# A change to a kernel

A Trainium2 kernel in raw Bass. Each change is traced through the code before it is run; then its result is given, and at the end why.

## The inputs

From the reference program:

~~~python
D_MODEL = 1024
BATCH = 1
SEQ = 256
DEPTH = 2
HEAD_DIM = 64
EPS = 1e-6
DA_HEADS = 4
DA_QK = HEAD_DIM
DA_V = 2 * HEAD_DIM
DA_WIDTH = DA_HEADS * DA_V
Q_BLOCK = 128
ROPE_THETA = 500000.0
ROT_DIM = HEAD_DIM // 4
SC_WIDTH = 256
SC_GROUPS = 4
CONV_W = 3
GLA_HEADS = 4
GLA_DK = 32
GLA_DV = 64
GLA_KW = GLA_HEADS * GLA_DK
GLA_VW = GLA_HEADS * GLA_DV
GLA_GATE_RANK = 16
GLA_GATE_TEMP = 16.0
GLA_CHUNK = 64
MIX_WIDTH = DA_WIDTH + SC_WIDTH + GLA_VW
IN_SIZES = (DA_HEADS * 2 * DA_QK, DA_HEADS * 2 * DA_QK, DA_WIDTH,
            SC_WIDTH, SC_WIDTH, SC_WIDTH,
            GLA_KW, GLA_KW, GLA_VW, GLA_VW, GLA_GATE_RANK)
IN_WIDTH = 3088
PEER_HEADS = 8
PEER_NKEYS = 128
PEER_EXPERTS = PEER_NKEYS * PEER_NKEYS
PEER_HALF = 128
PEER_QDIM = 2 * PEER_HALF
PEER_TOPK = 16
PEER_TOKEN_BLOCK = 128
N_MIXERS = 2
N_ATTN_LAYERS = (DEPTH + 1) // 2
N_RET_LAYERS = DEPTH // 2
NORM_EPS = 1e-6
N_NORMS = 6
D_FF = 2816
DILATED_GROUPS = ((128, 1), (512, 4), (2048, 16))
H_A = 16
def setup_inputs(seed=0):
    out = dict(first_inputs(seed))
    for name, value in second_inputs(seed + 1).items():
        if name != "x":
            out[name + "_2"] = value
    return out
def setup_inputs(seed=0):
    import zlib
    import numpy as np
    out = dict(_drawn_inputs(seed))
    spreads = {}
    factors = {'gla_norm': 3.687, 'norm_ffn': 3.923}
    for name, (base, spread) in spreads.items():
        noise = np.random.default_rng([zlib.crc32(name.encode()), seed]).standard_normal(out[name].shape)
        drawn = base * np.exp(spread * noise) if base else spread * noise
        out[name] = __import__('jax').numpy.asarray(drawn.astype(out[name].dtype))
    for name, factor in factors.items():
        out[name] = (out[name] * factor).astype(out[name].dtype)
    return out
~~~

## The kernel

This version passes the check below. Parts that the changes do not touch are left out, as marked.

~~~python
import concourse.bass as bass
from concourse import mybir
from concourse.alu_op_type import AluOpType as ALU
from contextlib import ExitStack, contextmanager
import math
import numpy as np
f32 = mybir.dt.float32
u32 = mybir.dt.uint32
i32 = mybir.dt.int32
ACT = mybir.ActivationFunctionType
AX = mybir.AxisListType.X
P = 128
# ... lines 13 to 29 left out
PH = 8
# ... lines 31 to 43 left out
NEG = -1e30
NBUCKET = 32
RH = 4
RV = 2048
CH = 512
SLOT = KD * CH
C_ID, C_MASK, C_SEL, C_BD, C_IOTA, C_INV = 0, 128, 384, 388, 644, 660
C_N = 668
R_COS, R_SIN, R_RELF, R_MF, R_RELB, R_MB = 0, 256, 512, 1024, 1536, 2048
R_N = 2560
TOEPW = 576
ROWW = NG * TOEPW
RES = 4
STEPS = SEQ // RES
NBLOCK = 13
WINDOW = 12
PAIRS = AH // 2
KEYS = 2 * SEQ
def constants():
    c = np.zeros((P, C_N), np.float32)
    c[:, C_ID:C_ID + P] = np.eye(P)
    q, k = np.arange(P)[:, None], np.arange(P)[None]
    c[:, C_MASK + P:C_MASK + 2 * P] = np.where(k <= q, 0.0, NEG)
    c[:, C_SEL:C_SEL + GH] = (q // GDK == np.arange(GH)[None]) * np.float32(GDK ** -0.5)
    c[:, C_BD:C_BD + SEQ] = (q // GDK == np.arange(GH * GDV)[None] // GDV)
    c[:, C_IOTA:C_IOTA + TOPK] = np.arange(TOPK)
    c[:, C_INV:C_INV + ROT] = np.float32(500000.0) ** (-np.arange(0, 2 * ROT, 2, dtype=np.float32) / np.float32(2 * ROT))
    r = np.zeros((P, R_N), np.float32)
    inv = (1.0 / (10000.0 ** np.linspace(0.0, 1.0, P, dtype=np.float32))).astype(np.float32)
    ang = inv[:, None] * np.arange(SEQ, dtype=np.float32)[None]
    r[:, R_COS:R_COS + SEQ] = np.cos(ang)
    r[:, R_SIN:R_SIN + SEQ] = np.sin(ang)
    for jt in range(NT):
        rel = np.arange(SEQ)[None] - (jt * P + np.arange(P)[:, None])
        s = slice(jt * SEQ, (jt + 1) * SEQ)
        r[:, R_RELF:R_MF][:, s] = np.maximum(rel, 0)
        r[:, R_MF:R_RELB][:, s] = rel >= 0
        r[:, R_RELB:R_MB][:, s] = np.maximum(-rel, 0)
        r[:, R_MB:R_N][:, s] = rel <= 0
    oh = np.zeros((NBUCKET + 1, ROWW), np.float32)
    groups = [0] * 7 + [1] * 3 + [2] * 3
    ahead = [3 - n for n in range(7)] + 2 * [1 - n for n in range(3)]
    for n in range(NBLOCK):
        dil = DIL[groups[n]]
        rel = RES * (STEPS - 1 - np.arange(2 * STEPS - 1)) + ahead[n]
        half, exact = NBUCKET // 2, NBUCKET // 4
        m = np.abs(rel)
        large = exact + (np.log(np.maximum(m, 1) / exact) / np.log(1024 / exact) * (half - exact)).astype(np.int64)
        large = np.minimum(large, half - 1)
        b = (rel > 0) * half + np.where(m < exact, m, large)
        b = np.where((rel % dil == 0) & (m <= RADIUS * dil), b, NBUCKET)
        oh[b, n * P + np.arange(2 * STEPS - 1)] = 1.0
    return {"tables": c, "ret_tables": r, "bucket_onehot": oh}
class Tally:
    def __init__(self, n=0):
        self.n, self.turns = n, []
    def at(self):
        v = self.n
        for reg, per in self.turns:
            v = reg * per + v
        return v
    def add(self, k=1):
        self.n += k
        return self.at()
    def one(self):
        self.n += 1
        return 1
@contextmanager
def turns(eng, trips, counted):
    with eng.Fori(0, trips) as i:
        before = {t: t.n for t in counted}
        for t, per in counted.items():
            t.turns.append((i, per))
        yield i
        for t, per in counted.items():
            assert t.n - before[t] == per, (t.n - before[t], per)
            t.turns.pop()
            t.n = before[t] + trips * per
PLAN = [("final", 0), ("swiglu", 0), ("dilated", 0), ("swiglu", 1), ("swiglu", 2), ("retention", 0), ("swiglu", 3)]
STAGES = DEPTH * NT
# ... lines 124 to 130 stand in the diff
SUB_BLOCKS = CHUNK * NT // SUB
DVE_AT = {
    "xupd": 18, "sum": 20, "normed": 22, "tail": 27, "gate": 30, "scan": 33, "diff0": 34, "diff1": 37, "glaq": 40,
    "kdn": 42, "prod0": 42, "rope": 46, "prod1": 48, "lam": 50, "sc0": 63, "states": 64, "sc1": 66, "sm0": 67,
    "intra": 69, "sc2": 72, "inter": 74, "sm1": 75, "sc3": 80, "gstats": 82, "convz": 83, "sm2": 84, "conv": 86,
    "sm3": 89, "stats": 95, "stats2": 96, "o0a": 101, "o1a": 104, "sum2": 104, "normed2": 107, "hT2": 109,
    "final": 20, "pre": 24, "early": 28, "mul0": 50, "mul1": 61, "mul2": 74, "mul3": 87}
ACT_AT = {
    "hT": 26, "gate": 33, "p4b": 34, "exps": 36, "trg": 37, "p0b": 40, "decay0": 40, "decay1": 43, "kdn": 46,
    "p1b": 47, "trq": 56, "p5b": 58, "trk": 59, "lam": 60, "sc0": 66, "wts": 66, "sc1": 69, "av0": 71, "p2b": 73,
    "sc2": 75, "pv0": 76, "av1": 79, "p3b": 81, "sc3": 83, "pv1": 84, "trG": 85, "trc": 87, "av2": 88, "pv2": 89,
    "av3": 93, "pv3": 96, "stats": 96, "trO": 100, "hT2": 111, "q0b": 117, "qt0": 118, "qs0": 122, "q1b": 123,
    "qt1": 128, "q2b": 129, "qs1": 131, "qt2": 134, "q3b": 136, "qs2": 137, "qt3": 138, "qs3": 140,
    "columns": 35, "silu0": 48, "silu1": 59, "turn0": 63, "silu2": 72, "turn1": 76, "silu3": 85, "turn2": 88, "turn3": 96}
PE_AT = {
    "hT": 26, "tail": 28, "p4a": 30, "gate": 32, "p4b": 32, "trg": 36, "p0a": 37, "p0b": 39, "p1a": 42, "kdn": 46,
    "p1b": 46, "c0": 49, "p5a": 53, "trq": 56, "p5b": 57, "trk": 59, "c1": 60, "sc0": 65, "states": 65, "p2a": 66,
    "sc1": 68, "intra": 69, "av0": 71, "p2b": 72, "sc2": 74, "inter": 75, "pv0": 75, "p3a": 76, "av1": 79, "p3b": 80,
    "sc3": 82, "pv1": 83, "trG": 86, "trc": 87, "av2": 88, "pv2": 89, "o0b": 90, "av3": 93, "o1b": 93, "pv3": 96,
    "trO": 100, "o0a": 102, "o1a": 105, "hT2": 111, "q0a": 113, "q0b": 116, "qt0": 118, "q1a": 119, "qs0": 122,
    "q1b": 122, "q2a": 125, "qt1": 127, "q2b": 128, "qs1": 131, "q3a": 131, "qt2": 134, "q3b": 135, "qs2": 137,
    "qt3": 138, "qs3": 140,
    "columns": 33, "gate0a": 40, "gate0b": 45, "gate1a": 51, "gate1b": 56, "turn0": 61, "gate2a": 64, "gate2b": 69, "turn1": 74,
    "gate3a": 77, "gate3b": 82, "turn2": 87, "turn3": 94}
POOL_AT = {
    "sum": 26, "diff0": 41, "diff1": 44, "inter": 80, "stats": 100, "sum2": 111,
    "final": 22, "pre": 26}
BASE = [-PE_AT["qs0"] - 2, -6] + [PICKS * (i - 1) for i in range(2, STAGES + 1)]
FOR_ACT = ["hT0", "hT1", "p4", "gT", "p0", "kdT", "p1", "qT", "p5", "kT", "a0", "p2", "o0", "a1", "p3", "o1", "ogT", "cT",
           "a2", "o2", "a3", "o3", "oT", "xT0", "xT1", "q0", "t0", "s0", "q1", "t1", "q2", "s1", "t2", "q3", "s2", "t3", "s3"]
class Strewn:
    def __init__(self, stage, early, at):
        self.slots = (BASE[i] + at[name] for i in range(STAGES + 1) for name in (stage(i) if i < STAGES else early()))
        self.at = next(self.slots)
    def upto(self, slot):
        while self.at is not None and self.at <= slot:
            self.at = next(self.slots, None)
def program(nc, a, out, scratch, plan):
    ctx = ExitStack()
    with ctx:
        def sb(name, shape, dt=f32):
            return ctx.enter_context(nc.sbuf_tensor(name, shape, dt))
        def sem(name):
            return ctx.enter_context(nc.semaphore(name))
        x = sb("x", [P, NT, D])
        xn = sb("xn", [P, NT, D])
        hT = sb("hT", [P, KD, SEQ])
        grow = sb("grow", [P, 2, D])
        tab = sb("tab", [P, C_N])
        ident = tab[:, C_ID:C_ID + P]
        mask2 = tab[:, C_MASK:C_MASK + SEQ]
        ones = sb("ones", [P, CHUNK])
        mhalf = sb("mhalf", [P, 16])
        st = sb("st", [P, 64])
        junk = sb("junk", [P, D])
        ARENA = 42528
        arena = sb("arena", [P, ARENA])
        pos = [0]
        def part(*shape, at=None):
            if at is not None:
                pos[0] = at
            n = math.prod(shape)
            v = arena[:, pos[0]:pos[0] + n]
            pos[0] += n
            assert pos[0] <= ARENA, pos
            if len(shape) == 1:
                return v
            names = "abcde"[:len(shape)]
            return v.rearrange(f"p ({' '.join(names)}) -> p {' '.join(names)}", **dict(zip(names, shape)))
        w = part(2, SLOT, at=0)
        wh = part(NHALF, HALF, at=0)
        wd = part(2, 2, D)
        M = part(SUB_BLOCKS, SUB, SUB, at=2 * SLOT)
        common = pos[0]
        lamrow = part(DEPTH, 4, QK)
        gainrow = part(DEPTH, P)
        glarow = part(DEPTH, GDV)
        convw = part(DEPTH, 2, 3)
        gatew = part(DEPTH, P)
        gateb = part(DEPTH)
# ... lines 211 to 220 left out
        score = part(PH, 2, NKEY)
# ... lines 222 to 254 left out
        zg, lg, cb, eb, qb, kd = (part(P) for _ in range(6))
# ... lines 256 to 378 left out
        def _(pe):
# ... lines 380 to 392 left out
            def chunk_natural(src, readers, banks=None, first=True, last=True):
# ... lines 394 to 396 left out
                for t in range(NT):
# ... lines 398 to 402 left out
                    for k in range(KD):
                        ins = nc.tensor.matmul(o, src[:, k, t * P:(t + 1) * P], wk[:, k, :],
                                               start=first and k == 0, stop=last and k == KD - 1)
# ... lines 406 to 441 left out
            def projected_by_tile(src, first=True, pairs=False):
                both = [next_slot(), next_slot()]
                for t in range(NT):
                    for c, s in enumerate(both):
# ... lines 446 to 448 left out
                        for k in range(KD):
                            if pairs and t == 0 and c == 0 and k >= KD - 2:
                                pe.wait_ge(outs_taken, k + 1)
                            ins = nc.tensor.matmul(pb[:, c + 2 * t, :], src[:, k, t * P:(t + 1) * P], wk[:, k, :],
                                                   start=first and k == 0, stop=k == KD - 1)
# ... lines 454 to 510 left out
            def half_chunk(o, part, first=0):
# ... lines 512 to 516 left out
                for k in range(KD // 2):
                    ins = nc.tensor.matmul(o, h1[:, part * (KD // 2) + k, :], wk[:, k, :],
                                           start=part == first and k == 0, stop=part != first and k == KD // 2 - 1)
# ... lines 520 to 538 left out
            def stage(i):
# ... lines 540 to 682 left out
                for c in range(2):
# ... lines 684 to 688 left out
                    half_chunk(outs[c], 1, first=1)
# ... lines 690 to 694 left out
                for c in range(2):
# ... lines 696 to 698 left out
                    half_chunk(outs[c], 0, first=1).then_inc(filled[1], 1)
# ... lines 700 to 808 left out
            def swiglu():
# ... lines 810 to 886 left out
                def down(j, first=False):
                    s = j % 2
                    pe.wait_ge(wd_ready[s], filledwd[s].add(16))
                    if first:
# ... lines 891 to 927 left out
                down(0, first=True)
# ... lines 929 to 1023 left out
            def retention():
                values, heads = [], []
# ... lines 1026 to 1058 left out
                def turned(h):
# ... lines 1060 to 1063 left out
                    heads.append((given[0].n, given[1].n))
# ... lines 1065 to 1084 left out
                copied(heads[1])
# ... lines 1086 to 1088 left out
                copied(heads[RH - 1])
                projected_by_tile(yT[:, KD:2 * KD, :], first=False)
# ... lines 1091 to 1098 left out
        def _(dve):
# ... lines 1100 to 1446 left out
            def route(u):
                i, h = divmod(u, PH)
# ... lines 1449 to 1469 left out
                V.tensor_copy(rif[:], ri[:]).then_inc(own_dve, own.one())
                cf = cand[:, :, :].rearrange("p a b -> p (a b)")
                V.max(csc[:, j, 0:8], cf).then_inc(own_dve, own.one())
                dve.wait_ge(own_dve, own.at())
                V.max_index(ci[:, 0:8], csc[:, j, 0:8], cf).then_inc(own_dve, own.one())
                V.match_replace(cand2[:], csc[:, j, 0:8], cf, -3e38).then_inc(own_dve, own.one())
                yield
                dve.wait_ge(own_dve, own.at())
                V.max(csc[:, j, 8:16], cand2[:]).then_inc(own_dve, own.one())
                dve.wait_ge(own_dve, own.at())
                V.max_index(ci[:, 8:16], csc[:, j, 8:16], cand2[:]).then_inc(own_dve, own.one())
                V.tensor_scalar(rsm[:, j, 0:1], csc[:, j, 0:1], -1.0, None, ALU.mult).then_inc(topk_ready, 1)
                dve.wait_ge(own_dve, own.at())
                V.tensor_single_scalar(cab[:, 0, :], ci[:], 4, ALU.logical_shift_right).then_inc(own_dve, own.one())
                V.tensor_single_scalar(cab[:, 1, :], ci[:], 15, ALU.bitwise_and).then_inc(own_dve, own.one())
                dve.wait_ge(own_dve, own.at())
                V.tensor_copy(caf[:], cab[:]).then_inc(own_dve, own.one())
                dve.wait_ge(own_dve, own.at())
                for m in range(2):
                    V.tensor_tensor(oh[:, m], caf[:, m, :].unsqueeze(2).broadcast_to([P, TOPK, TOPK]),
                                    iota_k, ALU.is_equal).then_inc(own_dve, own.one())
                yield
                dve.wait_ge(own_dve, own.at())
                for m in range(2):
                    V.tensor_tensor(oh[:, m], oh[:, m], rif[:, m, :].unsqueeze(1).broadcast_to([P, TOPK, TOPK]),
                                    ALU.mult).then_inc(own_dve, own.one())
                dve.wait_ge(own_dve, own.at())
                V.reduce_sum(ef[:], oh[:], AX).then_inc(own_dve, own.one())
                dve.wait_ge(own_dve, own.at())
                V.scalar_tensor_tensor(out=eidf[:], in0=ef[:, 0, :], scalar=float(NKEY), in1=ef[:, 1, :],
                                       op0=ALU.mult, op1=ALU.add).then_inc(own_dve, own.one())
                dve.wait_ge(own_dve, own.at())
                V.tensor_scalar(eid[:, j, :], eidf[:], float(L * NKEY * NKEY), None, ALU.add).then_inc(eid_ready, 1)
            def dot(n):
                row = urow[:, n % RING, :]
                dve.wait_ge(u_ready[n % RING], 16 * (n // RING + 1))
                V.tensor_tensor_reduce(out=row, in0=row, in1=xn[:, n // PICKS % NT, :], scale=1.0, scalar=0.0,
                                       op0=ALU.mult, op1=ALU.add,
                                       accum_out=hdot[:, n // TOPK % 4, n % TOPK:n % TOPK + 1]).then_inc(u_used, 1)
            def share(u):
                dve.wait_ge(exp_ready, u + 1)
                V.reciprocal(rsm[:, u % 4, 2:3], rsm[:, u % 4, 1:2]).then_inc(own_dve, own.one())
            def weight(u):
                dve.wait_ge(own_dve, own.at())
                dve.wait_ge(gel_ready, u + 1)
                V.scalar_tensor_tensor(out=wgt[:, u % 4, :], in0=gel[:, u % 4, :], scalar=rsm[:, u % 4, 2:3],
                                       in1=gex[:, u % 4, :], op0=ALU.mult, op1=ALU.mult).then_inc(wgt_ready, 1)
            rows = []
            def square_of(t):
                V.tensor_tensor_reduce(out=xn[:, t, :], in0=x[:, t, :], in1=x[:, t, :], scale=1.0, scalar=0.0,
                                       op0=ALU.mult, op1=ALU.add, accum_out=st[:, t:t + 1]).then_inc(own_dve, own.one())
                dve.wait_ge(own_dve, own.at())
                V.tensor_scalar(st[:, 2 + t:3 + t], st[:, t:t + 1], 1.0 / D, EPS, ALU.mult, ALU.add).then_inc(dve_pool, 1)
            def final_norm(t):
                dve.wait_ge(pool_dve, from_pool.add(1))
                V.scalar_tensor_tensor(out=x[:, t, :], in0=x[:, t, :], scalar=st[:, 4 + t:5 + t], in1=rows[0],
                                       op0=ALU.mult, op1=ALU.mult).then_inc(own_dve, own.one())
                dve.wait_ge(own_dve, own.at())
            def pre_norm(t):
                dve.wait_ge(pool_dve, from_pool.add(1))
                V.scalar_tensor_tensor(out=xn[:, t, :], in0=x[:, t, :], scalar=st[:, 4 + t:5 + t], in1=rows[1],
                                       op0=ALU.mult, op1=ALU.mult).then_inc(dve_pe, 1)
            def piece_hidden(j):
                dve.wait_ge(act_dve, from_act.add(1))
                V.tensor_tensor(gated[:, j % 2, :], gated[:, j % 2, :], pb[:, 7 - 2 * (j % 2), SEQ:2 * SEQ],
                                ALU.mult).then_inc(dve_pe, 1)
            def early():
                yield "final"
                square_of(0)
                yield "pre"
                rows.append(gains_row())
                final_norm(0)
                square_of(0)
                yield "early"
                rows.append(gains_row())
                pre_norm(0)
                for j in range(EARLY):
                    yield f"mul{j}"
                    piece_hidden(j)
            def first_block():
# ... lines 1550 to 1557 stand in the diff
                    dot(n)
                    if k == 0 and u:
# ... lines 1560 to 1568 stand in the diff
                        added(STAGES - 2)
                share(heads - 1)
                weight(heads - 1)
                dve.wait_ge(wgt_ready, heads)
                for n in range(SHARED, STAGES * PICKS):
                    dve.wait_ge(v_ready[n % RING], 16 * (n // RING + 1))
                    if n > SHARED:
                        dve.wait_ge(v_added, n - SHARED)
                    V.scalar_tensor_tensor(out=x[:, NT - 1, CH:D], in0=vrow[:, n % RING, CH:D],
                                           scalar=wgt[:, (heads - 1) % 4, n % TOPK:n % TOPK + 1], in1=x[:, NT - 1, CH:D],
                                           op0=ALU.mult, op1=ALU.add).then_inc(v_added, 1)
                dve.wait_ge(v_added, TOPK)
                added(STAGES - 1)
            def swiglu(last=False):
                if rows:
                    square_of(1)
                    final_norm(1)
                    square_of(1)
                    pre_norm(1)
                    told().then_inc(gains_used, 1)
                else:
                    norm()
                def first_hidden(t):
                    dve.wait_ge(act_dve, from_act.add(1))
                    V.tensor_tensor(ffs[:, 0, t, :], ffs[:, 0, t, :], pb[:, 7 - 2 * t, SEQ:2 * SEQ], ALU.mult).then_inc(dve_pe, 1)
                def hidden(j):
                    for m in range(2):
                        dve.wait_ge(act_dve, from_act.add(1))
                        V.tensor_tensor(ffh[:, j % 2, m, :], ffs[:, j % 2, m, :],
                                        pb[:, 4 + 2 * (j % 2) + m, SEQ:2 * SEQ], ALU.mult).then_inc(dve_pe, 1)
                if rows:
                    rows.clear()
                    for j in range(EARLY):
                        piece_hidden(j)
                    for j in range(EARLY, NPIECE):
                        hidden(j)
                else:
                    for t in range(NT):
                        first_hidden(t)
                    with turns(dve, (NPIECE - 1) // 2, {from_act: 4}):
                        hidden(1)
                        hidden(2)
                post_norm(0.5, last)
            def dilated():
                V.memset(buckets[NBUCKET:NBUCKET + 1, :], NEG).then_inc(own_dve, own.one())
                dve.wait_ge(own_dve, own.at())
                norm()
                for c in (1, 3):
                    dve.wait_ge(filled[1], got.add(1))
                    V.tensor_copy(by_residue(hT[:, 2 * c:2 * c + 2, :]), from_tokens(bank())).then_inc(took[1], 1)
                for g, c in bias_columns():
                    dve.wait_ge(filled[1], got.add(1))
                    V.tensor_copy(xnflat[0:AH, c], bank()[0:AH, 0:c.stop - c.start]).then_inc(took[1], 1)
                def projections(pair, step):
                    if step == 0:
                        dve.wait_ge(filled[1], got.add(1))
                        V.tensor_copy(kT2[:, pair, :], bank()[:, 0:SEQ]).then_inc(took[1], 1)
                    elif step == 1:
                        for dst in (kT2[:, KD + pair, :], kT2[:, 2 * KD + pair, :]):
                            dve.wait_ge(filled[1], got.add(1))
                            V.tensor_copy(dst, bank()[:, 0:SEQ]).then_inc(took[1], 1)
                    elif step == 3:
                        dve.wait_ge(filled[1], got.add(1))
                        V.tensor_copy(v2[:, 1, :].rearrange("p (g n) -> p g n", g=NG)[:, :, pair * P:(pair + 1) * P],
                                      bank()[:, 0:NG * P].rearrange("p (g n) -> p g n", g=NG)).then_inc(took[1], 1)
                def scores(u):
                    h, t = divmod(u, NT)
                    if u % 4 == 0:
                        pair = u // 4
                        dve.wait_ge(bias_ready[pair % 2], 64 * (pair // 2 + 1))
                    dve.wait_ge(pe_dve, from_pe.add(1))
                    s, o, b = ssc[:, u % 3], pb[:, u % 2, :], bias[:, h % 4, :]
                    V.scalar_tensor_tensor(out=s[:, 0:SEQ], in0=o[:, 0:SEQ], scalar=ADH ** -0.5,
                                           in1=b[:, t * P:t * P + SEQ][:, ::-1],
                                           op0=ALU.mult, op1=ALU.add).then_inc(own_dve, own.one())
                    near = b[:, 6 * STEPS:WINDOW * STEPS].rearrange("p (g c) -> p g c", g=2)[:, :, STEPS:3 * STEPS]
                    V.scalar_tensor_tensor(out=s[:, SEQ:KEYS].rearrange("p (g c) -> p g c", g=2),
                                           in0=o[:, SEQ:KEYS].rearrange("p (g c) -> p g c", g=2), scalar=ADH ** -0.5,
                                           in1=near[:, :, ::-1], op0=ALU.mult, op1=ALU.add).then_inc(scores_read, 1)
                    dve.wait_ge(own_dve, own.at())
# ... lines 1649 to 1797 left out
        def _(act):
# ... lines 1799 to 1846 left out
            def stage(i):
# ... lines 1848 to 1859 left out
                def scored(c):
                    if i:
                        act.wait_ge(eid_ready, (i - 1) * PH + 2 * c + 2)
# ... lines 1863 to 1946 left out
                act.wait_ge(filled[0], got.add(1))
                A.activation(bT[:, :, :], blocks(2)(bank()), ACT.Copy)
                A.activation(zc[:, :, 2:P + 2], blocks(4)(bank())[:, 2:4, :], ACT.Copy).then_inc(took[0], 1)
                for h in (2, 3):
                    yield f"av{h}"
                    weighted(h)
                    yield f"pv{h}"
                    attended(h)
                yield "stats"
                act.wait_ge(took[0], got.at() + 2)
                for h in range(QH):
                    ins = A.activation(sS[:, 0, h // 2, h % 2 * P:(h % 2 + 1) * P], oda[:, h, :], ACT.Square,
                                       accum_out=st[:, 40 + h:41 + h])
                ins.then_inc(act_dve, 1)
                yield "trO"
                taken(h1[:, 0:4, :], blocks(4))
                yield "hT2"
                taken(h1[:, 0:4, :], blocks(4))
                taken(h1[:, 4:8, :], blocks(4))
                def scaled(c):
                    yield f"q{c}b"
                    taken(qn[:], wide(CH))
                def turned(c):
                    yield f"qt{c}"
                    taken(pq[:, :, :], blocks(4))
                def keyed(c):
                    yield f"qs{c}"
                    scored(c)
                yield from scaled(0)
                yield from turned(0)
                yield from keyed(0)
                yield from scaled(1)
                for c in (2, 3):
                    yield from turned(c - 1)
                    yield from scaled(c)
                    yield from keyed(c - 1)
                yield from turned(3)
                yield from keyed(3)
            def shares(u):
                act.wait_ge(topk_ready, u + 1)
                A.activation(gex[:, u % 4, :], csc[:, u % 4, :], ACT.Exp, bias=rsm[:, u % 4, 0:1],
                             accum_out=rsm[:, u % 4, 1:2]).then_inc(exp_ready, 1)
            def gelu(u):
                act.wait_ge(u_used, (u + 1) * TOPK)
                A.activation(gel[:, u % 4, :], hdot[:, u % 4, :], ACT.Gelu).then_inc(gel_ready, 1)
            def diagonal(n):
                u, k = divmod(n, TOPK)
                act.wait_ge(wgt_ready, u + 1)
                if n >= DIAGS:
                    act.wait_ge(v_used, n - DIAGS + 1)
                A.activation(diag[:, n % DIAGS, :], ident, ACT.Copy, scale=wgt[:, u % 4, k:k + 1]).then_inc(diag_ready, 1)
            def piece_gates(j):
                act.wait_ge(pe_act, from_pe.add(1))
                A.activation(gated[:, j % 2, :], pb[:, 7 - 2 * (j % 2), 0:SEQ], ACT.Silu).then_inc(act_dve, 1)
            def piece_turn(j, t):
                act.wait_ge(pe_act, from_pe.add(1))
                A.activation(hiddenT[:, j, :, t * P:(t + 1) * P],
                             pb[:, 4 + 2 * (j % 2), 0:2 * P].rearrange("p (a s) -> p a s", a=2), ACT.Copy).then_inc(act_pe, 1)
            def early():
                yield "columns"
                for c in range(2):
                    taken(h1[:, 4 * c:4 * c + 4, :], blocks(4))
                yield "silu0"
                piece_gates(0)
                for j in range(1, EARLY):
                    yield f"silu{j}"
                    piece_gates(j)
                    yield f"turn{j - 1}"
                    piece_turn(j - 1, 0)
                yield f"turn{EARLY - 1}"
                piece_turn(EARLY - 1, 0)
            def first_block():
                rotation_tables()
                mixers = Strewn(stage, early, ACT_AT)
                mixers.upto(-1)
                shares(0)
                heads = STAGES * PH
                for n in range(STAGES * PICKS):
                    u, k = divmod(n, TOPK)
                    if k == 0 and u:
                        gelu(u - 1)
                    if n >= LAG_DIAG:
                        diagonal(n - LAG_DIAG)
                    if k == ROUTE_AT + 5 and u + 1 < heads:
                        shares(u + 1)
                    mixers.upto(n)
                gelu(heads - 1)
                for n in range(STAGES * PICKS - LAG_DIAG, STAGES * PICKS):
                    diagonal(n)
            def swiglu(last=False):
                if started[0]:
                    norm()
                def first_gates(t):
                    act.wait_ge(pe_act, from_pe.add(1))
                    A.activation(ffs[:, 0, t, :], pb[:, 7 - 2 * t, 0:SEQ], ACT.Silu).then_inc(act_dve, 1)
                def first_hidden():
                    act.wait_ge(pe_act, from_pe.add(1))
                    A.activation(ffh[:, 0, :, :], two(pb[:, 4, :]), ACT.Copy).then_inc(act_pe, 1)
                def gates(j, between=None):
                    for m in range(2):
                        if between is not None and m == 1:
                            between()
                        act.wait_ge(pe_act, from_pe.add(1))
                        A.activation(ffs[:, j % 2, m, :], pb[:, 4 + 2 * (j % 2) + m, 0:SEQ],
                                     ACT.Silu).then_inc(act_dve, 1)
                if not started[0]:
                    started[0] = True
                    columns(0)
                    columns(1)
                    piece_gates(0)
                    for j in range(1, EARLY):
                        piece_gates(j)
                        piece_turn(j - 1, 1)
                    gates(EARLY, between=lambda: piece_turn(EARLY - 1, 1))
                    for j in range(EARLY + 1, NPIECE):
                        gates(j)
                else:
                    for t in range(NT):
                        columns(t)
                        first_gates(t)
                    gates(1, between=first_hidden)
                    gates(2)
                    with turns(act, (NPIECE - 3) // 2, {from_pe: 4}):
                        gates(1)
                        gates(2)
                squares(last)
            def dilated():
                act.dma_start(onehot[0:NBUCKET + 1, :], a["bucket_onehot"]).then_inc(onehot_ready, 16)
                with nc.allow_non_contiguous_dma(reason="a small transposed table"):
                    act.dma_start(buckets[0:NBUCKET, :], a["rel_bias_2"].rearrange("h b -> b h"),
                                  allow_slow_non_contiguous=True).then_inc(onehot_ready, 16)
                norm()
                for c in (0, 2):
                    act.wait_ge(filled[0], got.add(1))
                    A.activation(by_residue(hT[:, 2 * c:2 * c + 2, :]), from_tokens(bank()), ACT.Copy).then_inc(took[0], 1)
                def projections(pair, step):
                    if step == 0:
                        for dst in (qT2[:, pair, :], qT2[:, KD + pair, :]):
                            taken(dst, wide(SEQ))
                    elif step == 1:
                        taken(qT2[:, 2 * KD + pair, :], wide(SEQ))
                    elif step == 2:
                        taken(v2[:, 0, :].rearrange("p (g n) -> p g n", g=NG)[:, :, pair * P:(pair + 1) * P],
                              lambda b: b[:, 0:NG * P].rearrange("p (g n) -> p g n", g=NG))
                def exponentials(u):
                    act.wait_ge(dve_act, from_dve.add(1))
                    A.activation(ssc[:, u % 3], ssc[:, u % 3], ACT.Exp, bias=st[:, 20 + u % 3:21 + u % 3],
                                 accum_out=st[:, 24 + u % 3:25 + u % 3]).then_inc(act_dve, 1)
                for step in range(4):
                    projections(0, step)
                exponentials(0)
                exponentials(1)
                for u in range(AH * NT):
                    taken(pT2[:], wide(KEYS))
                    if u // 4 + 1 < PAIRS:
                        projections(u // 4 + 1, u % 4)
                    if u + 2 < AH * NT:
                        exponentials(u + 2)
                squares()
            def retention():
                norm()
                columns(0)
                taken(rvals[:, 0, 0, :], wide(CH))
                columns(1)
                act.wait_ge(rtab_ready, 32)
                A.activation(dlg[:, 1, :], dlg[:, 0, :], ACT.Exp).then_inc(act_dve, 1)
                act.wait_ge(dve_act, from_dve.add(1))
# ... lines 2114 to 2169 left out
        def _(pool):
# ... lines 2171 to 2292 left out
            for name, L in plan:
                if name == "final":
                    for _ in range(2):
# ... lines 2296 to 2306 left out
        def _(sp):
# ... lines 2308 to 2452 left out
~~~

## The check

Each version is built for the chip and then run in the instruction-level simulator with its race detector on. The run must end, and the outputs must be finite and agree with the reference within bounds. A version can fail by a data race, a semaphore race, a deadlock, NaN or inf, wrong values, a read of memory that it has not written, or a refusal by the build. The simulator fills memory that was never written with NaN and refuses most reads of bytes that still belong to an earlier tile.

## Change 1, to the kernel above

~~~diff
--- before.py
+++ after.py
@@ -124,7 +124,7 @@
 PICKS = PH * TOPK
 SHARED = STAGES * PICKS - TOPK
 LAG_V, LAG_DIAG, LAG_SUM = 18, 19, 21
-ROUTE_AT = 6
+ROUTE_AT = 2
 HALF = KD // 2 * CH
 NHALF = 4
 IN_ORDER = (4, 0, 1, 5, 2, 3)
@@ -1550,8 +1550,9 @@
                 rotation_tables()
                 mixers = Strewn(stage, early, DVE_AT)
                 mixers.upto(-1)
-                for _ in route(0):
-                    pass
+                for u in range(2):
+                    for _ in route(u):
+                        pass
                 heads = STAGES * PH
                 for n in range(STAGES * PICKS):
                     u, k = divmod(n, TOPK)
@@ -1560,9 +1561,9 @@
                         share(u - 1)
                     if k == 1 and u:
                         weight(u - 1)
-                    if k == ROUTE_AT and u + 1 < heads:
+                    if k == ROUTE_AT and 1 < u + 1 < heads:
                         chosen = route(u + 1)
-                    if ROUTE_AT < k <= ROUTE_AT + 4 and u + 1 < heads:
+                    if ROUTE_AT < k <= ROUTE_AT + 4 and 1 < u + 1 < heads:
                         next(chosen, None)
                     mixers.upto(n)
                     if n == PICKS * (STAGES - 1) + DVE_AT["xupd"]:
~~~

### Trace

1. Hunks in order.
 - Constant: `ROUTE_AT` 6 → 2. It is read in the DVE `first_block` and in the ACT `first_block` (`k == ROUTE_AT + 5`).
 - DVE prologue: `route(0)` becomes `route(0)` and `route(1)`. It touches `score`, `csc`, `rsm`, `eid`, and semaphores `own_dve`, `topk_ready`, `eid_ready`.
 - DVE loop: the guards become `1 < u + 1 < heads`. Routing of head u+1 starts at k=2, with its segments at k=3..6 instead of 7..10.

2. Is every head routed exactly once? The prologue does 0 and 1. For u=0 the guard `1 < 1` is false, so nothing is routed. u=1 routes head 2, and so on up to u=30 routing head 31 (`STAGES` = 4, `heads` = 32). Each head increments `topk_ready` and `eid_ready` once, in head order. `chosen` is first assigned at u=1, k=2 and first used at k=3. The counts close.

3. Can `route(1)` run before the loop? `BASE[0]` = -122-2 = -124. ACT `qs0` of stage 0 is at 122-124 = -2, inside `mixers.upto(-1)`. `scored(c)` waits `eid_ready` for (i-1)*PH+2c+2, so one c covers two heads, and c=0 gives heads 0 and 1. Neither depends on a dot. ACT does `shares(0)` first, needing `topk_ready` 1, after its own slot -2. This closes.

4. Does the extra head overwrite live rows? `csc`, `rsm`, `gex` and `wgt` are read through u % 4 in the printed consumers. Routing at most one head ahead of the loop head (head 1 during head 0, head 2 from n=19) leaves the four slots apart. `scored` of stage 1, c=0 waits `eid_ready` ≥ 2, so the scores of heads 0 and 1 have been consumed. No collision is found here.

5. ACT now does `shares(u+1)` at k=7, before `mixers.upto(n)` of the same trip. Where does head 2 stand? Its scores come from `qs1` of stage 0: 131-124 = slot 7. DVE routes at n=19..22, ACT shares at n=16+7=23. The source is earlier on ACT's stream, so it closes.

6. First head of stage 1, u+1=8, u=7: DVE starts its first segment at n=112+3=115. `BASE[1]` = -6, so `qs0` is at 116 on ACT and PE. DVE may stand at 115 until ACT passes slot 116. ACT at n=116 needs `diagonal(97)`, hence `wgt_ready` ≥ 7, which `weight(6)` gave at n=113. Its `shares(8)` comes at n=119, after slot 116. Closed, with three trips to spare.

7. First head of stage 2, u+1=16, u=15: `BASE[2]` = PICKS*(2-1) = 128. ACT `qs0` of stage 2 is at 128+122 = 250; `qt0` is at 246. DVE starts `route(16)` at n=240+3=243 and signals `topk_ready` in the second segment, n=244. `shares(16)` on ACT now comes at n=240+7=247. Is the score of head 16 produced before that wait? On ACT, `mixers.upto(246)` stops with `self.at` = 250, so `keyed(0)` and its `scored(0)` have not been issued.

8. Follow the wait. ACT at n=247: `act.wait_ge(topk_ready, u + 1)` with u=16 needs 17. Heads 0..15 give 16. The 17th comes from `route(16)`, which divmod maps to i=2, h=0, the head pair filled by stage 2's `scored(0)`. That work sits at ACT slot 250, later in the same stream. The Trainium skill (architecture page) says each engine has its own instruction stream and synchronises only through semaphores; nothing lets ACT skip its wait. The cycle is ACT 247 → DVE `route(16)` → ACT slot 250.

9. Did the earlier code avoid this? There `shares(16)` was at k=11, n=251, one trip after `upto(250)`. DVE stood at n=247 for its scores, and ACT reached 250 needing `diagonal(231)`, so `wgt_ready` 15, from n=241. So the margin was one slot, and the four-slot move crosses it.

10. The head of `route`, including its wait for the scores, is left out. The printed `scored` guards reuse of the scores with `eid_ready`, and PE's `qs0` has slot 250 too, so the scores do not exist earlier. Stage 3 has the same distance: `qs0` at 378, `shares(24)` at 368+7=375.

11. Weighing: head count, prologue and buffer slots hold. The cycle at ACT n=247 does not depend on timing and is met before any output is written. The forecast is a hang, with ACT waiting on `topk_ready` ≥ 17 and DVE waiting on head 16's scores.

Verdict before the run: it deadlocks (chance of passing: 4 in 100).

### Result

The version deadlocked.

~~~text
DeadlockException: Deadlock detected!
simulate(): machine quiescent with 7 timeline(s) still parked — deadlock:
  Core 0: ACT waits for DVE, DVE waits for ACT.
  The program has branches, so an instruction said to be still to come may never run.
  Core 0: ACT is stuck at I-12396 (Activation, kernel.py:1988): best_scores_ready (Sem161) is 16 and must be >= 17. DVE I-8774 (TensorScalarPtr, kernel.py:1481) would add 1, but comes 22 instructions after I-8745, where DVE is stuck; 15 more instructions would add to it.
  Core 0: DVE is stuck at I-8745 (EventSemaphore, just before kernel.py:1455): bank_taken_by_act (Sem102) is 103 and must be >= 104. ACT I-12408 (Activation, kernel.py:1865) would add 1, but comes 8 instructions after I-12396, where ACT is stuck; 166 more instructions would add to it.
  Core 0: PL is stuck at I-16030 (RegisterMove, just before kernel.py:2233): u_rows_used (Sem158) is 244 and must be >= 245. DVE I-19356 (ISA, kernel.py:1506) would add 1, but comes 8 instructions after I-8745, where DVE is stuck; 267 more instructions would add to it.
  Core 0: PE is stuck at I-2272 (EventSemaphore, just before kernel.py:745): diagonals_ready (Sem160) is 229 and must be >= 230. ACT I-12399 (Activation, kernel.py:1998) would add 1, but comes 2 instructions after I-12396, where ACT is stuck; 282 more instructions would add to it.
  Core 0: SP is stuck at I-18508 (DMACopy, kernel.py:2329): weight_half_free_2 (Sem118) is 16 and must be >= 17. PE I-2278 (Matmult, kernel.py:719) would add 1, but comes 4 instructions after I-2272, where PE is stuck; 7 more instructions would add to it.
~~~

## Trying a fix

Steps 7 and 8 found it: `best_scores_ready` 16 against 17 is `shares(16)` on ACT at n=247, and `bank_taken_by_act` 103 against 104 is DVE's wait for ACT's slot 250. ACT must share after that slot, at k=11; this covers step 10's stage 3.

~~~diff
--- before.py
+++ after.py
@@ -2029,5 +2029,5 @@
                     if n >= LAG_DIAG:
                         diagonal(n - LAG_DIAG)
-                    if k == ROUTE_AT + 5 and u + 1 < heads:
+                    if k == ROUTE_AT + 9 and u + 1 < heads:
                         shares(u + 1)
                     mixers.upto(n)
~~~

`shares(16)` moves to n=251 and `shares(24)` to n=379, after `qs0` at 250 and 378. ACT's `diagonal(231)` needs `wgt_ready` 15, given at n=241, before DVE parks at 243. The risk is that parking four trips earlier starves Pool, whose loop is left out; PE asked only for diagonal 230, so the rows likely suffice. DVE has no mixer slot from 243 to 250. Counts stay unchanged, and `share(u-1)` still follows its exponential. Chance of passing: 88 in 100.

The patched version passed the check.

The pass confirms that sharing at k=11 breaks the cycle with DVE still routing from k=2; it was not run on a chip. Pool's rows rested on left-out lines, and they sufficed. The cause's "ACT must share after that slot, at k=11" is too narrow: k=12 to 15 also follow slot 250. Only heads 16 and 24 need the delay, yet the patch puts every later `shares` call back four trips, giving up that earlier start.

## Why change 1 failed

The rule comes from the code: on one in-order stream, the wait for a head's top-k must follow the copy that lets DVE compute it. Before the change, the offset of 11 trips placed the first `shares` of stages 1 to 3 after that copy; `shares(0)` follows it through `mixers.upto(-1)`.

A chip would hang too. The Trainium skill (tensor engine page) calls ScalarE and VectorE queues strict FIFO, and its page on hangs lists unsatisfiable semaphore waits as a cause.

The trace in hindsight. The forecast of a hang was right. Steps 7 and 8 decided it, and the patched version confirms it by moving ACT's wait alone. One detail is shown false: step 7's "signals `topk_ready` in the second segment, n=244". The message puts `dot(244)` 8 instructions after DVE's stuck wait and the `topk_ready` increment 22 after it. The printed second `max` part of `route` has too few instructions to fill that gap of 14, so a further yield stands in the left-out lines and the signal comes at n=245 or later. The cycle does not need that number. Step 10 inferred DVE's wait from left-out lines, and the result shows it as a wait on ACT's bank release. Step 11's "met before any output is written" also rests on left-out lines. Step 9's margin recounts correctly: 251 against 250.

To carry over. When a constant moves a wait earlier in an interleaved schedule, compare its trip with the slot of the same engine's work that feeds the awaited increment. Do this for the first head of every stage, because here stage 1 kept three trips of margin while stage 2 fell three short.
